# A change to a kernel

A Trainium2 kernel in raw Bass. Each change is traced through the code before it is run; then its result is given, and at the end why.

## The inputs

From the reference program:

~~~python
D_MODEL = 1024
BATCH = 1
SEQ = 256
DEPTH = 1
HEAD_DIM = 64
MOBA_HEADS = 8
DSA_HEADS = 8
N_HEADS = MOBA_HEADS + DSA_HEADS
MIX_WIDTH = N_HEADS * HEAD_DIM
MOBA_WIDTH = MOBA_HEADS * HEAD_DIM
DSA_WIDTH = DSA_HEADS * HEAD_DIM
MOBA_BLOCK = 256
MOBA_TOPK = 3
IDX_HEADS = 4
IDX_DIM = 64
DSA_TOPK_MAX = 256
N_BUCKETS = 32
MAX_DISTANCE = 4096
PEER_HEADS = 8
PEER_NKEYS = 128
PEER_EXPERTS = PEER_NKEYS * PEER_NKEYS
PEER_DKEY = 256
PEER_TOPK = 16
Q_CHUNK = 128
T_CHUNK = 128
EPS = 1e-6
PROJ_SIZES = (MOBA_WIDTH, MOBA_WIDTH, MOBA_WIDTH, DSA_WIDTH, DSA_WIDTH, DSA_WIDTH,
              IDX_HEADS * IDX_DIM, IDX_DIM, IDX_HEADS)
PROJ_WIDTH = 3 * MOBA_WIDTH + 3 * DSA_WIDTH + IDX_HEADS * IDX_DIM + IDX_DIM + IDX_HEADS
DEPTH_2 = 2
N_MIXERS = 2
ROPE_THETA = 10000.0
NORM_EPS = 1e-6
Q_BLOCK = 128
NSA_Q_HEADS = D_MODEL // HEAD_DIM
NSA_KV_HEADS = 4
NSA_GROUP = NSA_Q_HEADS // NSA_KV_HEADS
CMP_BLOCK = 32
CMP_STRIDE = 16
CMP_HIDDEN = 4 * HEAD_DIM
SEL_BLOCK = 64
def setup_inputs(seed=0):
    out = dict(first_inputs(seed))
    for name, value in second_inputs(seed + 1).items():
        if name != "x":
            out[name + "_2"] = value
    return out
def setup_inputs(seed=0):
    import zlib
    import numpy as np
    out = dict(_drawn_inputs(seed))
    spreads = {}
    factors = {'norm_attn': 7.068,
     'norm_ffn': 6.368,
     'norm_final': 7.559,
     'nsa_phi_b1_2': 44.17,
     'nsa_phi_b2_2': 41.144,
     'swa_sinks_2': 12.721,
     'ada_b_2': 3.611,
     'norm_g_2': 2.931,
     'nsa_cmp_pe_2': 4.271}
    for name, (base, spread) in spreads.items():
        noise = np.random.default_rng([zlib.crc32(name.encode()), seed]).standard_normal(out[name].shape)
        drawn = base * np.exp(spread * noise) if base else spread * noise
        out[name] = __import__('jax').numpy.asarray(drawn.astype(out[name].dtype))
    for name, factor in factors.items():
        out[name] = (out[name] * factor).astype(out[name].dtype)
    return out
~~~

## The kernel

This version passes the check below. Parts that the changes do not touch are left out, as marked.

~~~python
from contextlib import ExitStack
import numpy as np
import concourse.bass as bass
from concourse import mybir
F32 = mybir.dt.float32
F32R = mybir.dt.float32r
BF16 = mybir.dt.bfloat16
I32 = mybir.dt.int32
U32 = mybir.dt.uint32
ALU = mybir.AluOpType
ACT = mybir.ActivationFunctionType
AX = mybir.AxisListType.X
P = 128
D = 1024
DB = D // P
T = 256
# ... lines 17 to 30 left out
STREAM = [
# ... lines 32 to 35 left out
    ("nsa", 16),
# ... lines 37 to 39 left out
    ("swa", 10),
# ... lines 41 to 51 left out
NTH_SPLIT = {c: i for i, c in enumerate(SPLIT)}
# ... lines 53 to 56 left out
NTH_BY_DVE = {c: i for i, c in enumerate(BY_DVE)}
NTH_BY_POOL = {c: i for i, c in enumerate(BY_POOL)}
# ... lines 59 to 125 left out
START_AT = {piece: c for c, piece in enumerate(START_ORDER)}
# ... lines 127 to 175 left out
A_ACC2 = {v: i * D for i, v in enumerate([8, 9, 10, 6, 7, 11])}
# ... lines 177 to 180 left out
def two_blocks(nc, a):
    ctx = ExitStack()
    with ctx:
# ... lines 184 to 189 left out
        S = Sem()
# ... lines 191 to 206 left out
        HTL = at("ht_low", "ht", [P, DB, T], F32R)
        HTH = at("ht_high", "hth", [P, DB, T], F32R)
# ... lines 209 to 237 left out
        banks = ctx.enter_context(nc.psum_tensor("banks", [P, 8, 512], F32))
# ... lines 239 to 273 left out
        def y_wait(engine, n, t, hf):
            if t and hf:
                engine.wait_ge(S["chunk_used"], LAST_OF_Y[n] + 1)
# ... lines 277 to 325 left out
        HIDT = A(A_HIDT, T)
        window_rows = [slice(0, 60), slice(HD, HD + 60)]
        SQUARES = A(A_PT, D)
        WIKH, WIKL = narrow[:, 0], narrow[:, 1]
        NARROW_T = A(A_SCORE, T)
        WGH, WGL = narrow[:, 0, :, 0:48], narrow[:, 1, :, 0:48]
        RELU = A(A_RELU, 2, T)
        WG = A(A_WG, DB, 48)
        GATE = A(A_GATE, 2, 48)
        def rel(t, h):
            if t == 0:
                return banks[:, 5 - h % 2, (h % 2) * T + (h // 2) * P:(h % 2) * T + (h // 2 + 1) * P]
            return banks[:, 6 + h % 2, (h // 2) * T:(h // 2 + 1) * T]
        tile = [slice(0, P), slice(P, T)]
        half = [slice(0, HD), slice(HD, P)]
        def plan(kinds, unit0, step0, order=lambda s: 0):
            steps, unit = [], unit0
            for g in range(4):
                for t in range(TT):
                    ks = kinds(g)
                    for n, kind in enumerate(ks):
                        steps.append(dict(kind=kind, unit=unit, t=t, g=g, first=n == 0, last=n == len(ks) - 1))
                    unit += 1
            steps.sort(key=order)
            return [dict(s, n=step0 + i) for i, s in enumerate(steps)]
        att1 = plan(lambda g: ["moba" if g < 2 else "dsa"], 0, 0)
        att2 = plan(lambda g: ["sel", "win", "cmp"], 8, 8, lambda s: (s["g"], s["g"] == 0 and s["last"]))
        att3 = plan(lambda g: ["swa"], 16, 32)
        def width(s):
            return N_CMP if s["kind"] == "cmp" else P * (s["t"] + 1)
        chunk = FIRST_CHUNK
        OUTS = {}
        n_out = 0
        for name, n in [("qk1", 18), ("wq", 16), ("u", NKEYS), ("nsa", 16), ("up2", 32), ("swa", 10), ("up3", 32)]:
            OUTS[name] = n_out
            n_out += n
# ... lines 362 to 368 stand in the diff
            sp.dma_start(cvec[:], a["cvec"]).then_inc(S["c_loaded"], 16)
            sp.dma_start(X[:], a["x"].rearrange("a (t p) d -> p (a t) d", p=P)).then_inc(S["x_loaded"], 16)
            def load_chunk(c, more=0):
                s = c % SLOTS
                sp.wait_ge(S["chunk_used"], more + (c - SLOTS + 1))
                src = a["stream"][c] if isinstance(more, int) else a["stream"][bass.ds(more + c, 1)].rearrange("o p n -> (o p) n")
                sp.dma_start(ring[:, s, :], src).then_inc(S[f"slot{s}"], 16)
            def load_ada(i, slots, used, chunk_of_ada, landed, more=0):
                if used is not None:
                    sp.wait_ge(S["ada_used"], more + used)
                src = a["ada"][chunk_of_ada] if isinstance(more, int) else \
                    a["ada"][bass.ds(more + chunk_of_ada, 1)].rearrange("o p n -> (o p) n")
                sp.dma_start(A(slots[i % 2], D), src).then_inc(S[f"{landed}{i % 2}"], 16)
            for c in range(2 * DB):
                kind, k = START_ORDER[c]
                if c >= STARTS:
                    before, nth = START_ORDER[c - STARTS]
                    sp.wait_ge(S["row_pieces" if before == "row" else "ada_used"], nth + 1)
                sp.dma_start(A(ADA_START[c % STARTS], D), a["ada"][k if kind == "row" else DB + k]).then_inc(S[f"ada1_slot{c % STARTS}"], 16)
            for c in range(SLOTS):
                sp.dma_start(ring[:, c, :], a["stream"][c]).then_inc(S[f"slot{c}"], 16)
            def load_chunks(lo, hi):
                rounds = (hi - lo) // SLOTS
                if rounds:
                    with sp.Fori(0, rounds) as r:
                        for s in range(SLOTS):
                            load_chunk(lo + s, r * SLOTS)
                for c in range(lo + rounds * SLOTS, hi):
                    load_chunk(c)
            for k in range(DB):
                load_chunk(SLOTS + 2 * k)
                if k == 0:
                    sp.wait_ge(S["row_pieces"], 6)
                load_ada(k, ADA_QK1, ADA_BEFORE["qk1"] + k - 1 if k >= 2 else 6, 2 * DB + k, "ada_beside")
                load_chunk(SLOTS + 2 * k + 1)
            def load_ada_att1(k):
# ... lines 405 to 432 left out
            sp.wait_ge(S["chunk_used"], chunk["v"])
# ... lines 434 to 448 left out
            ahead = chunk["nsa"]
# ... lines 450 to 497 left out
        def _(pool):
# ... lines 499 to 518 left out
            low(chunk["nsa"] + 1)
            split_done(2)
            lows(chunk["nsa"] + 2, chunk["phi"])
            pool.memset(A(A_VCC, D + 4 * 2 * N_CMP), 0.0).then_inc(S["cmp_zeroed"], 1)
            lows(chunk["out2"] + HIGHS, chunk["mlp2"])
            lows(chunk["mlp2"] + 1, chunk["mlp2"] + 3)
            low(chunk["swa"] + 1)
            split_done(4)
            lows(chunk["swa"] + 2, chunk["mlp3"])
            lows(chunk["mlp3"] + 1, chunk["mlp3"] + 3)
        @block.tensor
        def _(pe):
            def arrived(c):
                pe.wait_ge(S[f"slot{c % SLOTS}"], 16 * (c // SLOTS + 1))
            def arrived_split(c, more=0):
                if c in NTH_BY_DVE:
                    pe.wait_ge(S["low_by_dve"], more + (NTH_BY_DVE[c] + 1))
                else:
                    pe.wait_ge(S["low_by_pool"], more + (NTH_BY_POOL[c] + 1))
                return WH[:, c % HIGHS, :], WL[:, c % SLOTS, :]
            def passes(out, w, x, start, stop, **kw):
                (wh, wl), (xh, xl) = w, x
                pe.matmul(out, wh, xh, start=start, stop=False, **kw)
                pe.matmul(out, wh, xl, start=False, stop=False, **kw)
                return pe.matmul(out, wl, xh, start=False, stop=stop, **kw)
            def columns_of(w, lo, n):
                return w[0][:, lo:lo + n], w[1][:, lo:lo + n]
            def chunk_blocks(c, out, rhs, more=0, middle=None):
                w = arrived_split(c, more)
                for k in range(DB):
                    if middle and k == DB // 2:
                        middle()
                    m = passes(out, columns_of(w, k * P, P), rhs(k), k == 0, k == DB - 1)
                m.then_inc(S["chunk_used"], 1)
            def out_bank(n, more=None):
                if more is None:
                    if n >= 2:
                        pe.wait_ge(S["out_taken"], n - 2 if n - 2 in PAIRED else n - 1)
                else:
                    pe.wait_ge(S["out_taken"], more + (n - 1))
# ... lines 559 to 573 stand in the diff
                first_pair(chunk[name], OUTS[name], norm)
                for m in range(2, n):
                    chunk_blocks(chunk[name] + m, out_bank(OUTS[name] + m), rhs)
                    for i in range(m + 1) if m == 2 else [m]:
                        between(i)
            def h_rhs(k):
                return HTH[:, k, :], HTL[:, k, :]
            def h_tile(k, t):
                return HTH[:, k, tile[t]], HTL[:, k, tile[t]]
            def norm_transpose(n, between=lambda: None):
                for t in range(TT):
                    if t:
                        between()
                    pe.wait_ge(S["xn_ready"], TT * n + t + 1)
                    for b in range(DB):
                        m = pe.matmul(xt(n, b)[:, tile[t]], (ZN if n == 2 else X)[:, t, b * P:(b + 1) * P], rdiag[:, t, :],
                                      start=True, stop=True)
                        if t == TT - 1 and b % 2:
                            m.then_inc(S["xt_ready"], 1)
            def y_ready(units, k):
                pe.wait_ge(S["y_low_ready"], units + 2 * (k // 2) + 2)
            def wait_high(n, k):
                if k in DVE_BLOCKS:
                    pe.wait_ge(S["hth_by_dve"], 2 * n + DVE_BLOCKS.index(k) + 1)
                else:
                    pe.wait_ge(S["hth_by_act"], 6 * n + ACT_BLOCKS.index(k) + 1)
            def keep_busy(n, bank):
                for _ in range(n):
                    pe.matmul(banks[:, bank, :], ident_b[:], const[:, 0:T].bitcast(BF16), start=True, stop=True)
            def ada_columns(accs, call):
                n = len(accs)
                for b in range(DB):
                    if b in (2, 5) and call in (5, 8, 9, 10):
                        keep_busy(2, 13 - SUM_BANK[call])
                    for v, acc in enumerate(accs):
                        at = b * n + v
                        m = pe.matmul(banks[:, SUM_BANK[call], at:at + 1], acc[:, b * P:(b + 1) * P], ones[:, 0:1],
                                      start=True, stop=True)
                m.then_inc(S["ada_summed"], 1)
            def ada_row_half(accs, bank, hf):
                n = len(accs)
                for v, acc in enumerate(accs):
# ... lines 616 to 629 left out
            def deep(name, chunks, cols, per=1, ready=None, y=None, rows_after=(), bank=0):
                lead = LEAD if y is not None else 0
                for c in range(chunks - lead):
# ... lines 633 to 641 left out
                    m.then_inc(S["chunk_used"], 1)
# ... lines 643 to 645 left out
                for t in range(TT if lead else 0):
                    for k in range(chunks - lead, chunks):
# ... lines 648 to 654 left out
                        if t:
                            m.then_inc(S["chunk_used"], 1)
# ... lines 657 to 664 left out
            def scores(s, keys, queries):
# ... lines 666 to 669 left out
                if kind == "swa":
# ... lines 671 to 675 left out
                outs = [banks[:, 2 * (n % 2) + j % 2, (j // 2) * T:(j // 2) * T + w] for j in range(4)]
                for pair in range(2 if kind == "cmp" else 0):
                    o = banks[:, 2 * (n % 2) + pair, :].rearrange("p (i c) -> p i c", i=2)[:, :, 0:w]
                    pe.matmul(o, Q2[:, 2 * g + pair, tile[t]], KCC[:, g, :, :], start=True, stop=False, skip_group_check=True)
                for j in range(0 if kind == "cmp" else 4):
                    h = 4 * g + j
                    hp = half[h % 2]
                    pe.matmul(outs[j], queries(s, h)[hp, tile[t]], keys(s, h)[hp, 0:w], start=j < 2, stop=False,
                              skip_group_check=True)
                for par in range(2):
# ... lines 686 to 689 left out
                    if kind in ("moba", "dsa"):
                        first = 4 * g + par
                        m = pe.matmul(o, flip, BIAS[:, first:first + 3:2, T - w:T], start=False, stop=kind == "moba",
                                      skip_group_check=True)
                    if kind == "dsa":
                        m = pe.matmul(o, ident_b[:], mask(sel_b[:, t, 0:w]), start=False, stop=True, skip_group_check=True)
                    if kind in ("sel", "win"):
                        m = pe.matmul(last, ident_b[:], mask(mask_b[:, 0, P:T]), start=False, stop=True, skip_group_check=True)
                    if kind == "swa":
                        m = pe.matmul(o, ident_b[:], mask(mask_b[:, 1, T - w:T]), start=False, stop=True, skip_group_check=True)
                    if kind == "cmp":
                        m = pe.matmul(o, ident_b[:], mask(cmp_b[:, t, 0:w]), start=False, stop=True, skip_group_check=True)
# ... lines 702 to 715 left out
            def values(s, vals, shared):
# ... lines 717 to 721 left out
                if s["kind"] == "cmp":
                    for pair in range(2):
                        m = pe.matmul(banks[:, 6 + u % 2, pair * P:(pair + 1) * P], VCC[:, g, pair, :], PT[:, n % 2, 0, 0, :],
                                      start=False, stop=s["last"], skip_group_check=True)
                elif shared:
                    for kt in range(kts):
                        for par in range(2):
                            m = pe.matmul(banks[half[par], 6 + u % 2, 0:T], vals(s, 4 * g, kt), PT[:, n % 2, par::2, kt, :],
                                          start=s["first"] and kt == 0, stop=s["last"] and kt == kts - 1, skip_group_check=True)
                else:
                    for jj in range(2):
                        for kt in range(kts):
                            for j in (2 * jj, 2 * jj + 1):
                                m = pe.matmul(banks[half[j % 2], 6 + u % 2, (j // 2) * P:(j // 2 + 1) * P],
                                              vals(s, 4 * g + j, kt), PT[:, n % 2, j, kt, :],
                                              start=s["first"] and j < 2 and kt == 0, stop=s["last"] and kt == kts - 1,
                                              skip_group_check=True)
                m.then_inc(S["values_done"], 1)
            def attention(steps, keys, queries, vals, beside={}, sums={}, shared=True):
# ... lines 741 to 744 left out
                for i, s in enumerate(steps):
# ... lines 746 to 781 left out
            out = out_bank(OUTS["qk1"])
            for i, k in enumerate(BLOCK_ORDER):
# ... lines 784 to 787 left out
            m.then_inc(S["chunk_used"], 1)
            chunk_blocks(chunk["qk1"] + 1, out_bank(OUTS["qk1"] + 1), h_rhs)
# ... lines 790 to 793 left out
            for m in range(2, 18):
                chunk_blocks(chunk["qk1"] + m, out_bank(OUTS["qk1"] + m), h_rhs)
# ... lines 796 to 800 left out
            pe.wait_ge(S["out_taken"], OUTS["qk1"] + 18)
# ... lines 802 to 831 left out
            pe.wait_ge(S["out_taken"], OUTS["wq"] + 16)
            for t in range(TT):
                for hp in range(16):
# ... lines 835 to 841 left out
                    if t == 1 and hp % 8 == 7:
                        m.then_inc(S["chunk_used"], 1)
                    elif hp % 4 == 3:
                        m.then_inc(S["sk_ready"], 1)
            u0, o0 = chunk["u"], OUTS["u"]
            with pe.Fori(0, WOVEN // SLOTS) as r:
                for s in range(SLOTS):
                    out = out_bank(o0 + s, r * SLOTS)
# ... lines 850 to 860 left out
            def woven(i, more=0):
                out = out_bank(o0 + WOVEN + i, more)
# ... lines 863 to 869 left out
            for j in range(WOVEN + GROUPS // 2, NKEYS):
                chunk_blocks(u0 + j, out_bank(o0 + j), h_rhs)
            v0 = chunk["v"]
            def expert(j, t, first, last, w):
                x = gated(j)
                for hf in range(2):
                    m = passes(y_part(t, hf), (x[:, 0, tile[t]], x[:, 1, tile[t]]), columns_of(w, hf * 512, 512), first, last,
                               skip_group_check=True)
# ... lines 878 to 880 left out
            def experts(j, first, more=0):
# ... lines 882 to 885 left out
                m.then_inc(S["chunk_used"], 1)
# ... lines 887 to 902 left out
            for t in range(TT):
                for j in range(NKEYS - LEAD, NKEYS):
# ... lines 905 to 907 left out
                    if t:
                        m.then_inc(S["chunk_used"], 1)
            def rope(units, u0, raw0, more):
                for i, (raw, kind, par) in enumerate(units):
                    u = u0 + i
                    pe.wait_ge(S["out_taken"], raw0 + raw + 1)
# ... lines 914 to 926 left out
            def roped_product(name, n, units, u0, norm, beside={}):
                by = {}
                for i, u in enumerate(units):
                    by.setdefault(u[0], []).append((i, u))
                def between(m):
                    for i, u in by.get(m - 1, []):
                        rope([u], u0 + i, OUTS[name], 0)
# ... lines 934 to 936 left out
                for m in (n - 1,):
                    for i, u in by.get(m, []):
                        rope([u], u0 + i, OUTS[name], 0)
            def mlp(name, norm):
                c0, o0, h0 = chunk["mlp" + name], OUTS["up" + name], 32 * (int(name) - 2)
                def up(c, n, more=None):
                    chunk_blocks(c, out_bank(n, more), h_rhs, more=0 if more is None else more * 2)
# ... lines 944 to 950 left out
                def down(c, j, first=False, more=0):
# ... lines 952 to 955 left out
                    m.then_inc(S["chunk_used"], 1)
                first_pair(c0, o0, norm)
                for j in range(4):
                    up(c0 + 2 + 2 * j, o0 + 2 + j)
                    down(c0 + 3 + 2 * j, j, first=j == 0)
                with pe.Fori(0, 6) as r:
                    for j in range(4, 8):
                        up(c0 + 2 + 2 * j, o0 + 2 + j, more=r * 4)
                        down(c0 + 3 + 2 * j, j, more=r * 4)
                for j in range(30, 32):
                    up(c0 + 28 + j, o0 + j)
                for t in range(TT):
                    for j in range(32 - LEAD, 32):
                        w = arrived_split(c0 + 32 + j)
                        pe.wait_ge(S["hidden_ready"], h0 + j + 1)
                        m = down_tile(w, j, t, False, j == 31)
                        if t:
                            m.then_inc(S["chunk_used"], 1)
# ... lines 974 to 982 left out
            roped_product("nsa", 16, ROPES2, 0, 2, beside={13: narrow_gates})
            def half_sum(hf):
                for b in range(4 * hf, 4 * hf + 4):
                    at = T + b
                    m = pe.matmul(banks[:, SUM_BANK[7], at:at + 1], A(A_ACC2[8], D)[:, b * P:(b + 1) * P], ones[:, 0:1], start=False, stop=True,
                                  skip_group_check=True)
# ... lines 989 to 994 left out
            pe.wait_ge(S["out_taken"], OUTS["nsa"] + 16)
            deep("nsa_v", 4, 512, per=2, bank=6)
            def phi_hidden():
# ... lines 998 to 1000 left out
                for q in range(4):
# ... lines 1002 to 1004 left out
                    for l in range(4):
                        for kv in range(2):
                            m = pe.matmul(banks[window_rows[kv], 7, 0:T], WIN[:, kv, 4 * q + l, :],
                                          ring[:, (c + kv) % SLOTS, l * T:(l + 1) * T], start=q == 0 and l == 0, stop=False,
                                          skip_group_check=True)
                            if l == 3:
                                m.then_inc(S["chunk_used"], 1)
                pe.wait_ge(S["ones_row_ready"], 1)
                for kv in range(2):
                    m = pe.matmul(banks[window_rows[kv], 7, 0:T], ones_row[0:1, 0:60], A(A_B1R, 2, T)[0:1, kv, :],
                                  start=False, stop=True, skip_group_check=True)
# ... lines 1016 to 1057 left out
            def turn_values():
                pe.wait_ge(S["out_taken"], OUTS["swa"] + 2)
# ... lines 1060 to 1062 left out
            roped_product("swa", 10, ROPES3, ROPE2, 4, beside={2: turn_values})
# ... lines 1064 to 1072 left out
        def _(act):
# ... lines 1074 to 1085 left out
                junk = XN[:, t, :] if n == 1 else SQUARES
                part, at = 72 + 2 * (n % 2) + t, 2 * n + t
                for hf in range(2):
                    act.wait_ge(S["x_ready"], x_group([0, 3, 4, 5][HALVED.index(n)], t, hf))
                    to = at if hf else part
                    act.activation(junk[:, cols[hf]], X[:, t, cols[hf]], ACT.Square, accum_out=small[:, to:to + 1])\
                        .then_inc(S["act_sums"], 1)
                act.wait_ge(S["act_sums"], SQUARED[n] + 2 * t + 2)
                act.wait_ge(S["x_bias"], 2 * HALVED.index(n) + t + 1)
                act.activation(small[:, 16 + at:17 + at], small[:, at:at + 1], ACT.Sqrt,
                               scale=1.0 / D, bias=small[:, part + 4:part + 5]).then_inc(S["rms_ready"], 1)
            def y_squares(k, t):
                at = 2 * (k % 2) + t
                part, rest, bias, rms = (small[:, i + at:i + at + 1] for i in (48, 64, 68, 52))
                y_wait(act, 2 + k, t, 0)
                act.activation(SQUARES[:, cols[0]], y_part(t, 0), ACT.Square, accum_out=part).then_inc(S["y_sums"], 1)
                act.wait_ge(S["y_sums"], 4 * k + 2 * t + 1)
                act.activation(bias, part, ACT.Identity, scale=1.0 / D, bias=epsc[:]).then_inc(S["y_bias"], 1)
                y_wait(act, 2 + k, t, 1)
                act.activation(SQUARES[:, cols[1]], y_part(t, 1), ACT.Square, accum_out=rest).then_inc(S["y_sums"], 1)
                act.wait_ge(S["y_sums"], 4 * k + 2 * t + 2)
                act.wait_ge(S["y_bias"], 2 * k + t + 1)
                act.activation(rms, rest, ACT.Sqrt, scale=1.0 / D, bias=bias).then_inc(S["y_rms"], 1)
            def take_ada(n, call):
                act.wait_ge(S["ada_rows_ready"], ROW_CALLS.index(call) + 1)
                bank = SUM_BANK[call] - 1
                act.activation(A(ADA_ROWS[call], D)[0:n, :], banks[0:n, bank:bank + 2, :].rearrange("p a b -> p (a b)"), ACT.Copy)\
                    .then_inc(S["ada_rows_taken"], 1)
            def load_roots():
                act.activation(small[:, 62:63], epsc[:], ACT.Sqrt)
            def high(c, more=None):
                slot, n = f"slot{c % SLOTS}", 16 * (c // SLOTS + 1)
                act.wait_ge(S[slot], n if more is None else more * 16 + n)
                act.activation(WH[:, c % HIGHS, :], ring[:, c % SLOTS, :], ACT.Copy).then_inc(S["high_ready"], 1)
            def used(c, more=None, between=lambda: None):
                act.wait_ge(S["chunk_used"], c + 1 if more is None else more * SLOTS + (c + 1))
                between()
                if c + HIGHS in NTH_SPLIT:
                    high(c + HIGHS, more)
            def scaled(n):
                layer, kind = divmod(n, 2)
                act.wait_ge(S["scl_ready"], n + 1)
                v = 6 * layer + (SH2 if kind else SH1)
                def take_high(i):
                    b = ACT_BLOCKS[i]
                    act.wait_ge(S["ht_by_act"], 6 * n + i + 1)
                    act.activation(HTH[:, b, :], HT[:, b, :], ACT.Copy).then_inc(S["hth_by_act"], 1)
                for i, b in enumerate(ACT_BLOCKS):
                    act.wait_ge(S["xt_ready"], DB // 2 * n + b // 2 + 1)
                    act.activation(HT[:, b, :], xt(n, b), ACT.Identity,
                                   scale=scl[:, n, b:b + 1], bias=mod[:, v, b:b + 1]).then_inc(S["ht_by_act"], 1)
                    if i:
                        take_high(i - 1)
                take_high(5)
            def take(name, n, dst, func=ACT.Copy, scale=lambda m: 1.0, between=lambda m: None):
                for m in range(n):
                    used(chunk[name] + m)
                    act.activation(dst(m), out_home(OUTS[name] + m), func, scale=scale(m)).then_inc(S["out_taken"], 1)
                    between(m)
            def exps(s):
                n, w = s["n"], width(s)
                act.wait_ge(S["negmax_ready"], n + 1)
                if n >= 2:
                    act.wait_ge(S["probs_transposed"], n - 1)
                for j in range(4):
                    bank, col = (j // 2, j % 2) if s["kind"] == "cmp" else (j % 2, j // 2)
                    dst = PACKED[:, n % 2, 32 * j:32 * j + w] if s["kind"] == "cmp" else PR[:, n % 2, j, 0:w]
                    m = act.activation(dst, banks[:, 2 * (n % 2) + bank, col * T:col * T + w],
                                       ACT.Exp, bias=negmax[:, n % 2, j:j + 1], accum_out=sums[:, n % 2, j:j + 1])
                if s["kind"] == "swa":
                    act.wait_ge(S["sink_shifted"], n + 1 - att3[0]["n"])
                    act.activation(dsink[:, n % 2, :], dsink[:, n % 2, :], ACT.Exp).then_inc(S["exp_done"], 1)
                else:
                    m.then_inc(S["exp_done"], 1)
            def take_probs(s):
                n, w = s["n"], width(s)
                act.wait_ge(S["probs_transposed"], n + 1)
                if n >= 2:
                    act.wait_ge(S["values_done"], n - 1)
                kts = -(-w // P)
                if s["kind"] == "cmp":
                    act.activation(PT[:, n % 2, 0, 0, :], banks[:, 4, 0:P], ACT.Copy).then_inc(S["pt_taken"], 1)
                else:
                    act.activation(PT[:, n % 2, :, 0:kts, :],
                                   banks[:, 4:6, :].rearrange("p b (j k c) -> p (b j) k c", j=2, k=2)[:, :, 0:kts, :],
                                   ACT.Copy).then_inc(S["pt_taken"], 1)
            def take_values(s):
                n, u = s["n"], s["unit"]
                act.wait_ge(S["values_done"], n + 1)
                act.activation(HTH[:, 2 * s["g"]:2 * s["g"] + 2, tile[s["t"]]],
                               banks[:, 6 + u % 2, 0:T].rearrange("p (j c) -> p j c", j=2), ACT.Copy)\
                    .then_inc(S["y_high_ready"], 1)
            def attention(steps, first=lambda i: None, beside=lambda i: None):
                exps(steps[0])
                for i, s in enumerate(steps):
                    first(i)
# ... lines 1182 to 1216 left out
            act.wait_ge(S["chunk_used"], 1)
# ... lines 1218 to 1234 left out
            outs = banks[:, 4:6, :].rearrange("p a b -> p (a b)")[:, T:T + 4 * P]
            act.activation(outs, outs, ACT.Relu).then_inc(S["index_taken"], 1)
            act.wait_ge(S["index_ready"], 2)
            outs = banks[:, 6:8, :].rearrange("p a b -> p (a b)")
            act.activation(outs, outs, ACT.Relu).then_inc(S["index_taken"], 1)
# ... lines 1240 to 1268 left out
            for t in range(TT):
                for q in range(4):
                    if t and q % 2:
                        act.wait_ge(S["chunk_used"], chunk["subkeys"] + q // 2 + 1)
# ... lines 1273 to 1276 left out
            def experts(first, last):
                c0, o0 = chunk["u"], OUTS["u"]
                def take_gelu(c, o, dst, r):
                    used(c, r)
                    act.activation(dst, banks[:, 6 + o % 2, 0:T], ACT.Gelu).then_inc(S["out_taken"], 1)
                for j in range(first * SLOTS, (first + 1) * SLOTS):
                    take_gelu(c0 + j, o0 + j, GA[:, j, :], None)
                if last == first + 1:
                    return
                with act.Fori(first + 1, last) as r:
                    for s in range(SLOTS):
                        take_gelu(c0 + s, o0 + s, GA[:, bass.ds(r * SLOTS + s, 1), :].rearrange("p o t -> p (o t)"), r)
# ... lines 1289 to 1310 left out
            def woven(i, r=None):
# ... lines 1312 to 1314 left out
                def take_gelu():
                    out = banks[:, 6 + (OUTS["u"] + WOVEN + i) % 2, 0:T]
# ... lines 1317 to 1335 left out
                gated_high(j)
            act.wait_ge(S["out_taken"], OUTS["u"] + NKEYS)
            with act.Fori(0, NKEYS // SLOTS - 1) as r:
                for s in range(SLOTS):
                    used(chunk["v"] + s, r, lambda: gated_high(s + 2, r * SLOTS))
            ahead = {NKEYS - 8: [NKEYS - 6], NKEYS - 7: [NKEYS - 5, NKEYS - 4], NKEYS - 6: [NKEYS - 3, NKEYS - 2],
                     NKEYS - 5: [NKEYS - 1]}
            take_ada(1, 4)
            for j in range(NKEYS - SLOTS, NKEYS - LEAD):
                used(chunk["v"] + j, None, lambda: [gated_high(i) for i in ahead[j]])
                if j in (NKEYS - 8, NKEYS - 7):
                    f = j - (NKEYS - 8)
                    act.wait_ge(S["phase_ready"], f + 1)
                    act.activation([SIN, COS][f], [SIN, COS][f], ACT.Sin).then_inc(S["tables_ready"], 1)
                if j == NKEYS - 6:
                    load_roots()
                if j == NKEYS - 5:
                    take_gate(1)
            used(chunk["v"] + NKEYS - 4)
            square_sum(2, 0)
            square_sum(3, 0)
            used(chunk["v"] + NKEYS - 3)
            used(chunk["v"] + NKEYS - 2)
            square_sum(2, 1)
            square_sum(3, 1)
            scaled(2)
            used(chunk["v"] + NKEYS - 1)
            last_unit = {}
            for i, (raw, kind, par) in enumerate(ROPES2):
                last_unit[raw] = i
            for m in range(16):
                used(chunk["nsa"] + m)
                o = OUTS["nsa"] + m
                if m in (2, 3):
                    dst, scale = VC[:, m - 2, :], 1.0
                else:
                    dst, scale = RAW[:, m % 3, :], 0.125 if 4 <= m < 12 else 1.0
                    if m >= 3 and m - 3 in last_unit:
                        act.wait_ge(S["rope_done"], last_unit[m - 3] + 1)
                act.activation(dst, out_home(o), ACT.Copy, scale=scale).then_inc(S["out_taken"], 1)
                if m == 14:
                    act.wait_ge(S["gate_products"], 1)
                    act.activation(TURN[0:48, :], banks[0:48, 4, 0:T], ACT.Copy).then_inc(S["gate_turning"], 1)
                if m == 5:
                    act.wait_ge(S["rope_done"], 2)
                    for kv, src in ((0, KC), (1, VC)):
                        if kv:
                            act.wait_ge(S["out_taken"], OUTS["nsa"] + 4)
                        for par in range(2):
                            for shift in range(2):
                                act.dma_start(Z[half[shift], kv, par::2, 0:T - 1], src[half[par], :, shift:shift + T - 1])\
                                    .then_inc(S[f"z_loaded{kv}"], 16)
            act.wait_ge(S["gate_ready"], 1)
            act.activation(GATE, banks[:, 5, 0:T].rearrange("p (t c) -> p t c", t=2)[:, :, 0:48], ACT.Exp, scale=-1.0)\
                .then_inc(S["gate_taken"], 1)
            for c in range(4):
                used(chunk["nsa_v"] + c)
            for t in range(TT):
                act.activation(VV[:, t, :], banks[:, 6 + t, :], ACT.Copy).then_inc(S["vv_taken"], 1)
            def take_hidden(i):
                if i == 1:
                    act.wait_ge(S["phi_done"], 1)
                    for r in window_rows:
                        act.activation(HIDT[r, :], banks[r, 7, 0:T], ACT.Gelu_apprx_tanh).then_inc(S["hid_ready"], 1)
            def beside_att2(i):
                if i == 2:
                    act.wait_ge(S["cmp_ready"], 1)
                    act.wait_ge(S["cmp_zeroed"], 1)
                    for par in range(2):
                        act.activation(KCC[half[par], :, par, :], banks[half[par], 7, 0:60].rearrange("p (g c) -> p g c", g=4),
                                       ACT.Identity, bias=A(A_B2K, 1)[half[par], :]).then_inc(S["cmp_taken"], 1)
                    for j in range(4):
                        rows = slice(32 * j, 32 * j + N_CMP)
                        act.activation(VCC[rows, :, j // 2, (j % 2) * HD:(j % 2 + 1) * HD],
                                       banks[rows, 7, T:2 * T].rearrange("p (g c) -> p g c", g=4), ACT.Copy).then_inc(S["cmp_taken"], 1)
                if i >= len(att2) - HIGHS:
                    used(chunk["phi"] + 8 + i - len(att2))
            attention(att2, take_hidden, beside_att2)
            def hidden(name):
                c0, o0, base = chunk["mlp" + name], OUTS["up" + name], 32 * (int(name) - 2)
                def relu(j, more=None):
                    if more is not None:
                        act.wait_ge(S["hidden_ready"], more * 4 + (base + j - 1))
                    elif j >= 2:
                        act.wait_ge(S["hidden_ready"], base + j - 1)
                    act.activation(RELU[:, j % 2, :], out_home(o0 + j) if j < 2 else banks[:, 6 + (o0 + j) % 2, 0:T], ACT.Relu)\
                        .then_inc(S["out_taken"], 1)
                for j in range(2):
                    used(c0 + j, None, lambda: relu(j))
                for j in range(4):
                    used(c0 + 2 + 2 * j, None, lambda: relu(j + 2))
                    used(c0 + 3 + 2 * j)
                with act.Fori(1, 7) as r:
                    for j in range(4):
                        used(c0 + 2 + 2 * j, r, lambda: relu(j + 2, r))
                        used(c0 + 3 + 2 * j, r)
                for j in range(30, 32):
                    used(c0 + 28 + j, None, lambda: relu(j))
            def branch_end(k, first):
                y_squares(k, 0)
                used(first)
                x_squares(4 + k, 0)
                used(first + 1)
                y_squares(k, 1)
                used(first + 2)
                x_squares(4 + k, 1)
                scaled(3 + k)
                used(first + 3)
            used_deep("out2", (2, 2), (3, 3))
            branch_end(0, chunk["out2"] + 4)
            hidden("2")
            branch_end(1, chunk["mlp2"] + 60)
            last_unit = {}
            for i, (raw, kind, par) in enumerate(ROPES3):
                last_unit[raw] = ROPE2 + i
            for m in range(10):
                used(chunk["swa"] + m)
                o = OUTS["swa"] + m
                if m >= 3 and m - 3 in last_unit:
                    act.wait_ge(S["rope_done"], last_unit[m - 3] + 1)
                act.activation(TURN if m == 1 else RAW[:, m % 3, :], out_home(o), ACT.Copy, scale=0.125 if m > 1 else 1.0)\
                    .then_inc(S["out_taken"], 1)
                if m == 3:
                    act.wait_ge(S["values_turned"], 1)
                    act.activation(VV[:, :, 0:P], banks[:, 4, 0:T].rearrange("p (t c) -> p t c", t=2), ACT.Copy)\
                        .then_inc(S["vv_taken"], 1)
            attention(att3)
            act.wait_ge(S["branch_gate_ready"], 4)
            used_deep("out3", (4, 2), (5, 3))
            branch_end(2, chunk["out3"] + 4)
            hidden("3")
            for t in range(TT):
                y_squares(3, t)
        @block.vector
        def _(dve):
            links = [0]
            def link(ins):
                links[0] += 1
                ins.then_inc(S["dve_link"], 1)
                dve.wait_ge(S["dve_link"], links[0])
            def add_ada(k, w, acc, layer):
                x = csilu[:, layer, k:k + 1]
                if k:
                    m = dve.scalar_tensor_tensor(out=acc, in0=w, scalar=x, in1=acc, op0=ALU.mult, op1=ALU.add)
                else:
                    m = dve.tensor_scalar(acc, w, x, None, ALU.mult)
                m.then_inc(S["ada_used"], 1)
            def mod_columns(vs, call):
                n = len(vs)
                vecs = slice(vs[0], vs[-1] + 1, vs[1] - vs[0] if n > 1 else 1)
                dve.wait_ge(S["ada_summed"], call + 1)
                dve.tensor_tensor(mod[:, vecs, :], banks[:, SUM_BANK[call], 0:n * DB].rearrange("p (b v) -> p v b", v=n),
                                  ada_b[:, vecs, :], ALU.add).then_inc(S["mod_ready"], 1)
                dve.wait_ge(S["mod_ready"], call + 1)
            def ada_piece(i, used, landed, slots, acc, layer, more=0, landed_more=0):
                dve.wait_ge(S[f"{landed}{i % 2}"], landed_more + 16 * (i // 2 + 1))
                dve.wait_ge(S["ada_used"], more + used)
                add_ada(i % DB, A(slots[i % 2], D), acc, layer)
            def branch_gate(n):
                layer, kind = divmod(n, 2)
# ... lines 1496 to 1521 left out
            def shift_banks(n):
# ... lines 1523 to 1529 left out
                def high(b):
                    i = 2 * n + DVE_BLOCKS.index(b) + 1
                    dve.wait_ge(S["ht_by_dve"], i)
                    dve.tensor_copy(HTH[:, b, :], HT[:, b, :]).then_inc(S["hth_by_dve"], 1)
                def rest(b):
# ... lines 1535 to 1538 left out
                    dve.tensor_tensor(HTL[:, b, :], HT[:, b, :], HTH[:, b, :], ALU.subtract).then_inc(S["ht_low"], 1)
# ... lines 1540 to 1548 left out
            def split_narrow(w, wh, wl):
                link(dve.tensor_copy(wh, w))
                dve.tensor_tensor(wl, w, wh, ALU.subtract).then_inc(S["narrow_split"], 1)
            def maxima(s):
# ... lines 1553 to 1556 left out
                if s["kind"] != "swa":
# ... lines 1558 to 1565 left out
            def scale_probs(s):
# ... lines 1567 to 1569 left out
                if kind == "swa":
# ... lines 1571 to 1582 left out
            def y_low(s):
                dve.wait_ge(S["y_high_ready"], s["unit"] + 1)
                y = slice(2 * s["g"], 2 * s["g"] + 2), tile[s["t"]]
                dve.tensor_tensor(HTL[:, y[0], y[1]], banks[:, 6 + s["unit"] % 2, 0:T].rearrange("p (j c) -> p j c", j=2),
                                  HTH[:, y[0], y[1]], ALU.subtract).then_inc(S["y_low_ready"], 1)
            def attention(steps, beside=lambda i: None):
                maxima(steps[0])
                for i, s in enumerate(steps):
# ... lines 1591 to 1722 left out
            for t in range(TT):
# ... lines 1724 to 1738 left out
                for i, (op, k) in enumerate([(ALU.logical_shift_right, 4), (ALU.bitwise_and, 15)]):
# ... lines 1740 to 1773 left out
            def apply_gelu(i, more=0):
                dve.wait_ge(S["gelu_ready"], more + (i + 1))
                g = GA[:, WOVEN + i, :] if isinstance(more, int) else GA[:, bass.ds(more + (WOVEN + i), 1), :].rearrange("p o t -> p (o t)")
                o = OUTS["u"] + WOVEN + i
                dve.tensor_tensor(g, banks[:, 6 + o % 2, 0:T], g, ALU.mult).then_inc(S["out_taken"], 1)
            def woven(i, more=0):
                dve.wait_ge(S["out_taken"], more + (OUTS["u"] + WOVEN + i))
# ... lines 1781 to 1803 left out
            for i in range(GROUPS // 2, NKEYS - WOVEN):
                dve.wait_ge(S["out_taken"], OUTS["u"] + WOVEN + i)
# ... lines 1806 to 1832 left out
            def phases():
# ... lines 1834 to 1838 left out
                for f, r in enumerate([SIN, COS]):
# ... lines 1840 to 1866 left out
            for t in range(TT):
# ... lines 1868 to 1873 left out
                if t == 0:
                    low(chunk["nsa"])
# ... lines 1876 to 1879 left out
            def rope(units, u0, dst, only=None):
                for i, (raw, kind, par) in enumerate(units):
# ... lines 1882 to 1960 left out
            def hidden(name):
                c0, o0, base = chunk["mlp" + name], OUTS["up" + name], 32 * (int(name) - 2)
# ... lines 1963 to 1965 left out
                def one(j, more=0):
                    s = j % 2
                    dve.wait_ge(S["out_taken"], more + (o0 + j + 1))
# ... lines 1969 to 1975 left out
                for j in range(2):
                    one(j)
                    low(c0 + j + 4)
                    ada(j)
                for j in range(2, 4):
                    one(j)
                    low(c0 + 2 * j + 2)
                    low(c0 + 2 * j + 3)
                    ada(j)
                with dve.Fori(0, 3) as r:
                    for j in range(4, 12):
                        one(j, r * 8)
                        low(c0 + 2 * j + 2, r * 16)
                        low(c0 + 2 * j + 3, r * 16)
                        ada(j, r)
                for j in (28, 29):
                    one(j)
                    low(c0 + 2 * j + 2)
                    low(c0 + 2 * j + 3)
                for j in (30, 31):
                    one(j)
                    low(c0 + 32 + j)
# ... lines 1998 to 2013 left out
            branch_end(1, chunk["swa"])
# ... lines 2015 to 2083 left out
~~~

## The check

Each version is built for the chip and then run in the instruction-level simulator with its race detector on. The run must end, and the outputs must be finite and agree with the reference within bounds. A version can fail by a data race, a semaphore race, a deadlock, NaN or inf, wrong values, a read of memory that it has not written, or a refusal by the build. The simulator fills memory that was never written with NaN and refuses most reads of bytes that still belong to an earlier tile.

## Change 1, to the kernel above

~~~diff
--- before.py
+++ after.py
@@ -362,7 +362,9 @@
         ROPE2, ROPE3 = len(ROPES2), len(ROPES3)
         PAIRED = [OUTS[name] for name in ("wq", "nsa", "up2", "swa", "up3")]
         def out_home(n):
-            return banks[:, 2 if n in PAIRED else 6 + n % 2, 0:T]
+            if n - 1 in PAIRED:
+                return banks[:, 7, T:2 * T]
+            return banks[:, 7 if n in PAIRED else 6 + n % 2, 0:T]
         block = ctx.enter_context(nc.Block())
         @block.sync
         def _(sp):
@@ -559,15 +561,16 @@
                 return out_home(n)
             def first_pair(c, o, norm):
                 ws = [arrived_split(c + i) for i in range(2)]
-                outs = [out_bank(o + i) for i in range(2)]
+                pe.wait_ge(S["out_taken"], o)
+                outs = [out_home(o + i) for i in range(2)]
                 for i, k in enumerate(BLOCK_ORDER):
                     wait_high(norm, k)
-                    for (wh, wl), out in zip(ws, outs):
-                        pe.matmul(out, wh[:, k * P:(k + 1) * P], HTH[:, k, :], start=i == 0, stop=False)
-                        pe.matmul(out, wl[:, k * P:(k + 1) * P], HTH[:, k, :], start=False, stop=False)
+                    for n, (wh, wl) in enumerate(ws):
+                        pe.matmul(outs[n], wh[:, k * P:(k + 1) * P], HTH[:, k, :], start=i == 0 and n == 0, stop=False, skip_group_check=True)
+                        pe.matmul(outs[n], wl[:, k * P:(k + 1) * P], HTH[:, k, :], start=False, stop=False, skip_group_check=True)
                     pe.wait_ge(S["ht_low"], DB * norm + i + 1)
-                    for (wh, wl), out in zip(ws, outs):
-                        m = pe.matmul(out, wh[:, k * P:(k + 1) * P], HTL[:, k, :], start=False, stop=i == DB - 1)
+                    for n, (wh, wl) in enumerate(ws):
+                        m = pe.matmul(outs[n], wh[:, k * P:(k + 1) * P], HTL[:, k, :], start=False, stop=i == DB - 1, skip_group_check=True)
                         if i == DB - 1:
                             m.then_inc(S["chunk_used"], 1)
             def product(name, n, rhs, norm, between=lambda m: None):
~~~

### Trace

1. Hunks in order.
 - Hunk 1, `out_home`: the first output o of a pair moves from `banks[:, 2, 0:T]` to `banks[:, 7, 0:T]`. The second, o+1, moves from `banks[:, 6 + n % 2, 0:T]` to `banks[:, 7, T:2 * T]`. Both share bank 7.
 - Hunk 2a, `first_pair`: two `out_bank` calls, with their waits on `out_taken`, become one `pe.wait_ge(S["out_taken"], o)`.
 - Hunk 2b: `start` is set only for `i == 0 and n == 0`, and `skip_group_check=True` is added. The `chunk_used` increments are unchanged.

2. Numbers. `NKEYS` is defined in lines left out; the reference has 128 keys. With 128: qk1 = 0, wq = 18, u = 34, nsa = 162, up2 = 178, swa = 210, up3 = 220. Every pair start o is even.
 - Before: o in bank 2, o+1 in bank 7, o+2 in bank 6, o+3 in bank 7.
 - After: o and o+1 in bank 7, o+2 in bank 6, o+3 in bank 7, columns 0:256.

3. Size. Each output is 256 fp32 columns and a bank holds 512. Columns 0:256 and 256:512 fit and are disjoint. Both outputs remain PSUM outputs of TensorE.

4. Do two groups accumulate correctly in one bank? The Trainium skill, "PSUM — Partial Sum Buffer", states that the first matmul's flag clears the written-bits of the whole bank over the quadrants written, and that later groups on disjoint columns may omit it.
 - i = 0, n = 0: `start=True` clears bank 7 over 128 partitions and writes 0:256; the `wl` matmul adds.
 - i = 0, n = 1: bits at 256:512 are clear, so `wh` overwrites and `wl` adds.
 - i = 1 to 7: every matmul adds.
 No second `start` falls inside the pair, so the sums are right.

5. The wait before the pair. For o = 18 the old code ran `out_bank(18)`: 16 is not in `PAIRED`, so it waited for 17. `out_bank(19)` then waited for 18. The new wait is 18, the same final value, and it covers the read of output 17 in bank 7. Other readers of bank 7, such as the attention values, are kept off by waits that already protected the old write to `banks[:, 7, 0:T]` at this point. The writes to T:2T are new; an earlier user there, the `VCC` copy, precedes the next pair by whole phases. No printed line shows a fault here.

6. Reading o while o+1 is written: is bank 7 shared in time? At i = 7 the last loop issues two matmuls, n = 0 then n = 1, and each carries `m.then_inc(S["chunk_used"], 1)`. For nsa, with c = `chunk["nsa"]`:
 - the n = 0 matmul writes `banks[:, 7, 0:T]` and raises `chunk_used` to c+1;
 - the n = 1 matmul writes `banks[:, 7, T:2 * T]` and raises it to c+2.
 On ScalarE, at m = 0, `used(chunk["nsa"] + m)` waits for `chunk_used >= c + 1` and then `act.activation(dst, out_home(o), ACT.Copy, scale=scale)` reads `banks[:, 7, 0:T]`. That wait orders the read after the n = 0 matmul only.

7. Does another wait lie between? `used` calls `between()`, a no-op here, and then possibly `high(c + HIGHS)`, which waits on `slot…` only. That DMA is issued after `chunk_used >= c' - SLOTS + 1` for chunk c' = c + HIGHS. This reaches c+2 only if HIGHS > SLOTS. Both constants are left out, but `used(chunk["phi"] + 8 + i - len(att2))` and the preload of `SLOTS` ring slots give no sign of that, and a look-ahead beyond the ring would wait on chunks not yet consumed. At m = 0 the `rope_done` wait needs `m >= 3`. Nothing printed makes ScalarE wait for c+2 before this read.

8. The reverse order: TensorE's n = 1 matmul has no wait on `out_taken`; the only wait before it is `ht_low`. The ScalarE read of columns 0:256 and the TensorE write of columns 256:512 are therefore unordered, in bank 7, on all four quadrants. The same page states that a TensorE write and a ScalarE read in one bank and quadrant collide even at disjoint columns, and that PSUM is to be guarded by bank, not by address. In the old code the read was in bank 2 and the write in bank 7. This is a bank conflict that the change introduces.

9. The same at the other pairs.
 - wq, o = 18: `take` runs `used(chunk[name] + m)` and then reads `out_home(OUTS[name] + m)`, with the same c+1 wait. The call for wq is in lines left out.
 - up2 and up3: `used(c0 + j, None, lambda: relu(j))` at j = 0 reads `out_home(o0 + j)` directly after the wait for c0+1, before `high`. `relu(0)` has no `hidden_ready` wait, as j < 2. No instruction separates the wait from the read, so step 7's dependence on HIGHS does not arise here.
 - swa, o = 210: m = 0 reads bank 7 after c+1 as well.

10. Later outputs. For o+2 = 164, `out_bank` finds 162 in `PAIRED` and waits for 162 only, then writes bank 6. ScalarE reads bank 7 meanwhile, a different bank. For o+3 = 165, 163 is not in `PAIRED`, so the wait is for 164: outputs 162 and 163 have both been read. Only then does `start=True` clear bank 7. In `mlp`, `up(c0 + 2, o0 + 2)` and `up(c0 + 4, o0 + 3)` follow the same rule. This closes on `n - 1`.

11. Readers that hard-code `6 + o % 2`. `relu` uses `out_home` for j < 2. `take_gelu` and `apply_gelu` index from o = 34, which is not paired: 33 is not in `PAIRED`. `out_bank` inside `Fori` gets o0+6 and up, outside the pair. Every printed reader finds the address that was written, so no unwritten read follows.

12. Semaphore counts. `chunk_used` still rises twice per pair and `out_taken` once per output. The wait for o is no larger than the old one, so no deadlock is added. The group check is skipped by the flag on all three matmul lines.

13. Weighing. Values are right by step 4, counts are unchanged, and the build meets legal operands. The missing order of steps 6 to 9 is in the semaphore graph itself, so it holds on every schedule: the read of a pair's first output is not ordered against the last matmul into the second, in bank 7. It is probably first met at wq, and the printed lines show it plainly at up2. The doubt is whether the detector counts disjoint columns of one bank; the check names bank conflicts among data races. The forecast is a data race.

Verdict before the run: it fails with a data race (chance of passing: 17 in 100).

### Result

The version failed with a data race.

~~~text
PsumBankConflict: PSUM bank conflict (core 0): Activation READ(banks) and the earlier PE WRITE(banks) both use PSUM bank 7, partitions 0-31, and nothing orders them: the earlier instruction is PE instruction #961 and engine Activation is only synchronized with PE instructions through #960.
Prior Instruction I-2596 :  PE Matmult out=[dt.float32@banks_set+3840:[[4096, 128], [1, 256]]] in=[dt.float32r@ht_low_57_set+1792:[[2048, 128], [1, 256]], dt.float32r@weights_high_55_set+3968:[[4096, 128], [1, 128]]] start_tensor_calc=False stop_tensor_calc=True tile_size=(128, 128) tile_position=(0, 0)  update:S[chunk_used]++1
Current Instruction I-8259 : ACT Activation out=[dt.float32@arena_49_set+2048:[[32768, 128], [1, 256]]] in=[dt.float32@banks_set+3584:[[4096, 128], [1, 256]], 0, 1, 0] func=ActivationFunctionType.Copy  update:S[out_taken]++1
~~~

## Trying a fix

Steps 6 to 9 found it: PE #961, writing `banks_set+3840` (bank 7, column 256), is the n = 1 matmul; Activation is ordered only through #960 and reads `+3584` (column 0). The repair makes `used`, which serves every printed reader, wait for c+2.

~~~diff
--- before.py
+++ after.py
@@ -1121,6 +1121,7 @@
                 act.wait_ge(S[slot], n if more is None else more * 16 + n)
                 act.activation(WH[:, c % HIGHS, :], ring[:, c % SLOTS, :], ACT.Copy).then_inc(S["high_ready"], 1)
+            pair_chunks = [chunk[name] for name in ("wq", "nsa", "mlp2", "swa", "mlp3")]
             def used(c, more=None, between=lambda: None):
-                act.wait_ge(S["chunk_used"], c + 1 if more is None else more * SLOTS + (c + 1))
+                act.wait_ge(S["chunk_used"], c + 1 + (c in pair_chunks) if more is None else more * SLOTS + (c + 1))
                 between()
                 if c + HIGHS in NTH_SPLIT:
~~~

At a pair's first chunk ScalarE now waits for both last matmuls before it reads bank 7. TensorE waits on nothing between them and already holds both chunks' splits, so no deadlock should follow, and no count changes. Output o+3 still waits until both halves are taken. The remaining risk is a left-out reader that bypasses `used`, likely at wq, or a left-out user of bank 7. Chance of passing: 85 in 100.

The patched version passed the check.

The run confirms that the added wait removes the conflict and that no count or deadlock stands in its way; the patched version was not run on a chip. It cures the fault and keeps both outputs in bank 7. It gives up the overlap of ScalarE's first read with the pair's last matmul. The wait also precedes `high(c + HIGHS)`, a little more order than the read needs. No pair was tested alone.

## Why change 1 failed

The rule is in the Trainium skill, "PSUM — Partial Sum Buffer": two engines in one bank and quadrant collide even at disjoint columns. The passing kernel had the same `c + 1` wait, and was protected by `out_home` placing a pair's first output in bank 2. A chip would be harmed whenever the two overlap in time: the page reports a `PSUM_COLLISION` error and mostly wrong read data (not run).

The trace in hindsight. The forecast was right. These side statements are false, and none changes the verdict. Step 13 says that the check names bank conflicts among data races; the printed check does not mention them. Step 11 says that `out_bank` inside `Fori` gets o0+6 and up; that holds in `mlp`, but the loop over `u` calls `out_bank(o0 + s, r * SLOTS)` from s = 0, which is harmless because `u` is not in `PAIRED`. Step 8 calls `ht_low` the only wait before the n = 1 matmul; `first_pair` also waits in `arrived_split`, on `out_taken` for o and in `wait_high`, but none of these needs output o to have been read. The deciding steps that hold are 6 and, in its conclusion, 8.

The message settles the doubt of step 13: the detector counts disjoint columns of one bank. It also closes step 7 for the pair that it reports. Its function is Copy, so that pair is not up2 or up3, whose readers had the same gap by the printed code alone. For nsa and swa the gap also rests on `HIGHS` and `SLOTS`, and for wq on the call that is left out. The patched version adds the wait in one place, `used`.

Steps resting on left-out lines include 2 (`NKEYS`), 5 (earlier users of bank 7), 7 (`SLOTS`, `HIGHS`), 9 (the wq call). Step 12 guessed what `skip_group_check` does.

To carry over. When a change moves two matmul outputs into one PSUM bank, check that every read of either output is ordered against every matmul into that bank and quadrant, not only against its own output's: either the read waits for the matmul, or the matmul waits for the read. Disjoint columns give no protection.
